# A change to a kernel

A Trainium2 kernel in Tile. Each change is traced through the code before it is run; then its result is given, and at the end why.

## The inputs

From the reference program:

~~~python
D_MODEL = 1024
BATCH = 1
SEQ = 2048
DEPTH = 1
CHUNK = 64
RWKV_HEADS = 16
RWKV_HEAD_DIM = 64
RWKV_WIDTH = RWKV_HEADS * RWKV_HEAD_DIM
DECAY_LORA = 64
ICLR_LORA = 64
S5_GROUPS = 32
S5_GROUP_DIM = 16
S5_WIDTH = S5_GROUPS * S5_GROUP_DIM
S5_STATE = 64
SHIFT_WIDTH = 3 * RWKV_WIDTH + DECAY_LORA + ICLR_LORA
IN_WIDTH = SHIFT_WIDTH + RWKV_WIDTH + 2 * S5_WIDTH + 2 * D_MODEL
SPLIT_POINTS = (SHIFT_WIDTH,
                SHIFT_WIDTH + RWKV_WIDTH,
                SHIFT_WIDTH + RWKV_WIDTH + S5_WIDTH,
                SHIFT_WIDTH + RWKV_WIDTH + 2 * S5_WIDTH,
                SHIFT_WIDTH + RWKV_WIDTH + 2 * S5_WIDTH + D_MODEL)
RWKV_SPLITS = (RWKV_WIDTH, 2 * RWKV_WIDTH, 3 * RWKV_WIDTH, 3 * RWKV_WIDTH + DECAY_LORA)
RMS_EPS = 1e-6
LNX_EPS = 64e-5
DT_MIN = 1e-3
DT_MAX = 1e-1
kernel_name = 'rwkv7_s5_gated_hybrid_block'
_first_inputs = setup_inputs
_narrow_inputs = setup_inputs
~~~

The reference program's inputs, by name, type and shape:

~~~text
x: float32 [1, 2048, 1024]
norm_g: float32 [1, 1024]
w_in: float32 [1, 1024, 7296]
mu_shift: float32 [1, 3200]
w0: float32 [1, 1024]
w_up: float32 [1, 64, 1024]
a0: float32 [1, 1024]
a_up: float32 [1, 64, 1024]
k_k: float32 [1, 1024]
k_a: float32 [1, 1024]
r_k: float32 [1, 16, 64]
lnx_g: float32 [1, 1024]
lnx_b: float32 [1, 1024]
lam_re: float32 [1, 32, 64]
lam_im: float32 [1, 32, 64]
log_dt: float32 [1, 32]
b_re: float32 [1, 32, 64, 16]
b_im: float32 [1, 32, 64, 16]
c_re: float32 [1, 32, 16, 64]
c_im: float32 [1, 32, 16, 64]
d_skip: float32 [1, 32, 16]
w_glu: float32 [1, 512, 1024]
b_glu: float32 [1, 1024]
p_a: float32 [1, 1024, 1024]
p_b: float32 [1, 512, 1024]
w_out: float32 [1, 1024, 1024]
final_g: float32 [1024]
~~~

## The kernel

This version passes the check below. Parts that the changes do not touch are left out, as marked.

~~~python
import math
from contextlib import ExitStack
import concourse.bass as bass
import concourse.tile as tile
from concourse import mybir
from concourse._compat import with_exitstack
from concourse.masks import make_identity
F32 = mybir.dt.float32
F32R = mybir.dt.float32r
AF = mybir.ActivationFunctionType
ALU = mybir.AluOpType
PSUM = bass.MemoryType.PSUM
DRAM = bass.MemoryType.DRAM
P = 128
T = 2048
D = 1024
NP = 8
TB = 512
NTB = T // TB
C = 64
NC = TB // C
G = 32
GB = 4
SC = 8
NCH = T // SC
EH = math.exp(-0.5)
MAGIC = 12582912.0
RATE = 7.1
SETUP = 2
SKIP = ()
SOLVE = 3
# ... lines 32 to 68 left out
):
# ... lines 70 to 74 left out
    const = ctx.enter_context(tc.tile_pool(name="const", bufs=1))
    wp = ctx.enter_context(tc.tile_pool(name="wp", bufs=2))
    psg = ctx.enter_context(tc.tile_pool(name="psg", bufs=2, space=PSUM))
    psm = ctx.enter_context(tc.tile_pool(name="psm", bufs=3, space=PSUM))
    dram = ctx.enter_context(tc.tile_pool(name="dram", bufs=1, space=DRAM))
    def dtile(name, shape):
        return dram.tile(shape, F32, tag=name, name=name)
# ... lines 82 to 89 left out
    def ctile(name, shape, dt=F32):
        return const.tile(shape, dt, tag=name, name=name)
# ... lines 92 to 94 left out
    ones = wp.tile([P, 4, P], F32, tag="raw", name="ones")[:, 0, :]
# ... lines 96 to 115 left out
    prows = wp.tile([P, 4, P], F32, tag="raw", name="prows")[0:101, 0, :]
# ... lines 117 to 123 left out
    pps = psm.tile([P, 512], F32, tag="m", name="pps")
# ... lines 125 to 136 left out
    def mu(i):
        return prm[:, i:i + 1]
    def omm(i):
        return pd[:, i:i + 1]
    def col(base, i, tl=None):
        tl = prm if tl is None else tl
        return tl[:, base + i:base + i + 1]
    def dma_w(src, nk, name):
        raws = []
        for a in range(0, nk, 4):
            raw = wp.tile([P, 4, P], F32, tag="raw", name=f"raw_{name}_{a}")
            pool.dma_start(out=raw, in_=src[a * P:(a + 4) * P, :].rearrange("(k p) c -> p k c", p=P))
            raws.append(raw)
        return raws
    rest_ = []
    def split_later(hi, lo, src):
        act.copy(hi, src)
        rest_.append(lambda: dve.tensor_tensor(out=lo, in0=src, in1=hi.bitcast(F32), op=ALU.subtract))
    def split_w(raw, name, later=False):
        hi = wp.tile([P, 4, P], F32R, tag="whi", bufs=3, name=f"whi_{name}")
        lo = wp.tile([P, 4, P], F32R, tag="wlo", bufs=3, name=f"wlo_{name}")
        (split_later if later else split)(hi, lo, raw)
        return hi, lo
    def load_w(src, nk, name):
        return [split_w(raw, f"{name}_{i}") for i, raw in enumerate(dma_w(src, nk, name))]
    def gemm_g(ps, w, xs, nk, n=2):
        xhi, xlo = xs
        for k in range(nk):
            hi, lo = w[k // 4]
            pe.matmul(ps, hi[:, k % 4, :], xhi[:, k, :], start=(k == 0), stop=False)
            pe.matmul(ps, hi[:, k % 4, :], xlo[:, k, :], start=False, stop=False)
            pe.matmul(ps, lo[:, k % 4, :], xhi[:, k, :], start=False, stop=(k == nk - 1))
            if k % n == n - 1:
                yield 3 * n
    def gemm(ps, w, xs, nk):
        for _ in gemm_g(ps, w, xs, nk):
            pass
    def split(hi, lo, src, scale=None):
        if scale is None:
            act.copy(hi, src)
            dve.tensor_tensor(out=lo, in0=src, in1=hi.bitcast(F32), op=ALU.subtract)
        else:
            act.activation(out=hi, in_=src, func=AF.Copy, scale=scale)
            dve.scalar_tensor_tensor(out=lo, in0=src, scalar=scale, in1=hi.bitcast(F32), op0=ALU.mult, op1=ALU.subtract)
    phr = ctx.enter_context(ExitStack())
    hp = phr.enter_context(tc.tile_pool(name="hp", bufs=2, side="right"))
    ph1 = ExitStack()
    if True:
        one = ph1.enter_context(tc.tile_pool(name="one", bufs=1))
        up = ph1.enter_context(tc.tile_pool(name="up", bufs=2))
        u1 = ph1.enter_context(tc.tile_pool(name="u1", bufs=1))
        sm = ph1.enter_context(tc.tile_pool(name="sm", bufs=3))
        phz = ph1.enter_context(ExitStack())
        zp = phz.enter_context(tc.tile_pool(name="zp", bufs=3))
        pst = ph1.enter_context(tc.tile_pool(name="pst", bufs=2, space=PSUM))
        pso = ph1.enter_context(tc.tile_pool(name="pso", bufs=1, space=PSUM))
        drx = ph1.enter_context(tc.tile_pool(name="drx", bufs=2, space=DRAM))
        carry = one.tile([P, 25], F32, tag="carry", name="carry")
        pool.memset(carry, 0.0)
        ust = one.tile([P, NP, C], F32, tag="ust", name="ust")
        pool.memset(ust, 0.0)
        HS = (slice(0, 64), slice(64, 128))
        def drain(g):
            for _ in g:
                pass
        selr = one.tile([P, 32], F32, tag="selr", name="selr")
        pool.memset(selr, 0.0)
        for h in range(2):
            pool.memset(selr[HS[h], h:h + 1], 1.0)
        onec = one.tile([P, 1], F32, tag="onec", name="onec")
        pool.memset(onec, 1.0)
        def c3(t):
            return t.rearrange("p (c t) -> p c t", t=C)
        H, XW, XA, Z, GT, U = {}, {}, {}, {}, {}, {}
        def phase_a(tb, early):
            hhi = hp.tile([P, 8, TB], F32R, tag="hhi", name=f"hhi{tb}")
            hlo = hp.tile([P, 8, TB], F32R, tag="hlo", name=f"hlo{tb}")
            H[tb] = (hhi, hlo)
            def front(j, xs):
                t0 = tb * TB + j * P
                ss = sm.tile([P, 2], F32, tag="ss", name=f"ss_{tb}_{j}")
                for q in range(2):
                    if early:
                        xf = zp.tile([P, TB], F32, tag="rk"[q], name=f"x_{tb}_{j}_{q}")
                    else:
                        xf = u1.tile([P, TB], F32, tag="xh", bufs=2, name=f"x_{tb}_{j}_{q}")
                    sp.dma_start(out=xf, in_=x[t0:t0 + P, 512 * q:512 * q + 512])
                    xs.append(xf)
                yield
                for q in range(2):
                    junk = psm.tile([P, 512], F32, tag="m", name=f"junk_{tb}_{j}_{q}")
                    act.activation(out=junk, in_=xs[q], func=AF.Square, accum_out=ss[:, q:q + 1])
                dve.tensor_tensor(out=ss[:, 0:1], in0=ss[:, 0:1], in1=ss[:, 1:2], op=ALU.add)
                dve.tensor_scalar(out=ss[:, 0:1], in0=ss[:, 0:1], scalar1=1.0 / D, scalar2=1e-6, op0=ALU.mult, op1=ALU.add)
                pool.tensor_tensor(out=ss[:, 0:1], in0=ss[:, 0:1], in1=mhalf, op=ALU.pow)
                yield
                for q in range(2):
                    dve.tensor_scalar(out=xs[q], in0=xs[q], scalar1=ss[:, 0:1], scalar2=None, op0=ALU.mult)
                yield
            def back(j, xs):
                pss = []
                for q in range(2):
                    ps = psm.tile([P, 4, P], F32, tag="m", name=f"tps_{tb}_{j}_{q}")
                    for i in range(4):
                        pe.transpose(ps[:, i, :], xs[q][:, i * P:(i + 1) * P], ident)
                    pss.append(ps)
                    xv = xs[q].rearrange("p (k c) -> p k c", c=P)
                    dve.tensor_tensor(out=xv, in0=ps, in1=prm[:, 93 + 4 * q:97 + 4 * q].unsqueeze(2).to_broadcast([P, 4, P]), op=ALU.mult)
                for q in range(2):
                    split_later(hhi[:, 4 * q:4 * q + 4, j * P:(j + 1) * P], hlo[:, 4 * q:4 * q + 4, j * P:(j + 1) * P], xs[q].rearrange("p (k c) -> p k c", c=P))
            if early:
                nx = []
                drain(front(0, nx))
                yield
                for j in range(TB // P):
                    cur, nx = nx, []
                    if j + 1 < TB // P:
                        drain(front(j + 1, nx))
                    back(j, cur)
                    settle()
                    yield
            else:
                for j in range(TB // P):
                    cur = []
                    yield from front(j, cur)
                    back(j, cur)
                    yield
        def shift(ps, dst, ci):
            act.activation(out=dst, in_=ps, func=AF.Copy, scale=omm(ci))
            def rest():
                dve.scalar_tensor_tensor(out=dst[:, 1:TB], in0=ps[:, 0:TB - 1], scalar=mu(ci), in1=dst[:, 1:TB], op0=ALU.mult, op1=ALU.add)
                dve.scalar_tensor_tensor(out=dst[:, 0:1], in0=carry[:, ci:ci + 1], scalar=mu(ci), in1=dst[:, 0:1], op0=ALU.mult, op1=ALU.add)
                act.copy(carry[:, ci:ci + 1], ps[:, TB - 1:TB])
            rest_.append(rest)
        late = []
        DONE = dict(r=0, v=0)
        units = [(p, tb) for half in range(2) for p in range(NP) for tb in (2 * half, 2 * half + 1)]
        NU = len(units)
        def flush():
            for _ in range(len(late)):
                late.pop(0)()
        def settle():
            for _ in range(len(rest_)):
                rest_.pop(0)()
        class Job:
            def __init__(self, src, tbs, name, fin):
                self.src, self.tbs, self.name, self.fin = src, tbs, name, fin
                self.raws, self.w, self.bg, self.end, self.pre, self.need = None, [], None, None, None, None
            def dma(self):
                if self.raws is None:
                    self.raws = dma_w(self.src, 8, self.name)
            def split(self, i):
                self.dma()
                while len(self.w) <= i:
                    self.w.append(split_w(self.raws[len(self.w)], f"{self.name}_{len(self.w)}", True))
            def run(self):
                pss = [psg.tile([P, TB], F32, tag="g", name=f"p{self.name}_{tb}") for tb in self.tbs]
                if self.pre:
                    self.pre()
                for a in range(2):
                    self.split(a)
                    hi, lo = self.w[a]
                    for i, tb in enumerate(self.tbs):
                        xhi, xlo = H[tb]
                        ps = pss[i]
                        for k in range(4):
                            kk_ = 4 * a + k
                            pe.matmul(ps, hi[:, k, :], xhi[:, kk_, :], start=(kk_ == 0), stop=False)
                            pe.matmul(ps, hi[:, k, :], xlo[:, kk_, :], start=False, stop=False)
                            pe.matmul(ps, lo[:, k, :], xhi[:, kk_, :], start=False, stop=(kk_ == 7))
                            if k == 1:
                                if self.bg:
                                    next(self.bg, None)
                                yield
                        if a == 1:
                            late.append(lambda tb=tb, ps=ps: self.fin(tb, ps))
                        if self.bg:
                            next(self.bg, None)
                        if self.end and a == 1 and tb == self.tbs[-1]:
                            drain(self.end)
                        yield
        def stream(js):
            js = list(js)
            js[0].split(1)
            settle()
            js[1].dma()
            for i, j in enumerate(js):
                nxt = js[i + 1] if i + 1 < len(js) else None
                nx2 = js[i + 2] if i + 2 < len(js) else None
                while j.need and not j.need():
                    yield 1
                ny = 4 * len(j.tbs)
                for y, _ in enumerate(j.run()):
                    if y == ny // 4 and nxt:
                        nxt.split(0)
                    if y == ny - 2:
                        if nxt:
                            nxt.split(1)
                        if nx2:
                            nx2.dma()
                    flush()
                    yield
                    settle()
            flush()
            settle()
            flush()
            settle()
        def with_bg(js, g, gap):
            def spaced():
                for _ in g:
                    for _ in range(gap):
                        yield
            b = spaced()
            for j in js:
                j.bg = b
            js[-1].end = b
            return js
        def lora(tbs):
            def fin(tb, ps):
                zl = u1.tile([P, TB], F32, tag="sq", bufs=2, name=f"zl{tb}")
                shift(ps, zl, 24)
                XW[tb] = hp.tile([P, TB], F32R, tag="xw", name=f"xw{tb}")
                XA[tb] = hp.tile([P, TB], F32R, tag="xa", name=f"xa{tb}")
                def more():
                    act.activation(out=zl[0:64], in_=zl[0:64], func=AF.Tanh)
                    act.copy(XA[tb][64:128], zl[64:128])
                    act.copy(XW[tb][0:64], zl[0:64])
                    def last():
                        dve.tensor_tensor(out=XA[tb][0:64], in0=zl[64:128], in1=XA[tb][64:128].bitcast(F32), op=ALU.subtract)
                        dve.tensor_tensor(out=XW[tb][64:128], in0=zl[0:64], in1=XW[tb][0:64].bitcast(F32), op=ALU.subtract)
                    rest_.append(last)
                late.append(more)
            j = Job(w_in[:, 3072:3200], tbs, f"lora{tbs[0]}", fin)
            j.need = lambda: tbs[0] < 2 or DONE["r"] > 12 + tbs[0]
            return [j]
        def rkv(p, tbs):
            jobs = []
            for i, key in enumerate(("r", "k", "v")):
                def fin(tb, ps, i=i, key=key):
                    dst = zp.tile([P, TB], F32, tag=key, bufs=4 if key == "v" else 3, name=f"z{key}{tb}_{p}")
                    shift(ps, dst, i * 8 + p)
                    rest_.append(lambda: Z.__setitem__((p, tb, key), dst))
                j = Job(w_in[:, i * D + p * P:i * D + (p + 1) * P], tbs, f"{key}{p}{tbs[0]}", fin)
                last = units.index((p, tbs[-1]))
                j.need = lambda key=key, last=last: last - (4 if key == "v" else 3) < DONE["v" if key == "v" else "r"]
                jobs.append(j)
            return jobs
        base = {"u": 4224, "ga": 3200, "gb": 4736, "ma": 5248, "mb": 6272}
        def extra(kind, i, tbs):
            c0 = base[kind] + i * P
            def fin(tb, ps):
                nm = f"{kind}{i}_{tb}"
                t = u1.tile([P, TB], F32, tag="sq", bufs=2, name="ex" + nm)
                if kind == "gb" or kind == "ga":
                    act.activation(out=t, in_=ps, func=AF.Tanh, scale=0.5)
                    def rest():
                        GA.add((kind, i, tb))
                        dve.scalar_tensor_tensor(out=t, in0=t, scalar=1.0, in1=ps, op0=ALU.add, op1=ALU.mult)
                        pool.dma_start(out=(gb_d if kind == "gb" else ga_d)[tb][i * P:(i + 1) * P, :], in_=t)
                    rest_.append(rest)
                elif kind == "u":
                    tv, pv_ = t.rearrange("p (s c) -> p s c", s=SC), ps.rearrange("p (c s) -> p s c", s=SC)
                    for s in range(SC):
                        act.copy(tv[:, SC - 1 - s, :], pv_[:, s, :])
                    pool.dma_start(out=us_d[i][:, :, tb * 64:(tb + 1) * 64], in_=t.rearrange("p (s c) -> p s c", s=SC))
                else:
                    act.activation(out=t, in_=ps, func=AF.Tanh, scale=0.5)
                    dst = sa_d if kind == "ma" else sb_d
                    pool.dma_start(out=dst[tb][i * P:(i + 1) * P, :], in_=t)
            return Job(w_in[:, c0:c0 + P], tbs, f"{kind}{i}{tbs[0]}", fin)
        SP = {"sg": (u1, "sq", 2), "xh": (u1, "xh", 2)}
        def stile(kind, name):
            pl, tag, n = SP[kind]
            return pl.tile([P, TB], F32, tag=tag, bufs=n, name=name)
        def load_ya(tb):
            hhi = hp.tile([P, 8, TB], F32R, tag="hhi", name=f"yhi{tb}")
            hlo = hp.tile([P, 8, TB], F32R, tag="hlo", name=f"ylo{tb}")
            H[NTB + tb] = (hhi, hlo)
            for k in range(8):
                raw = stile("xh", f"yraw{tb}_{k}")
                sp.dma_start(out=raw, in_=ya_d[tb][k * P:(k + 1) * P, :])
                yield
                split_later(hhi[:, k, :], hlo[:, k, :], raw)
                yield
        def stage_a(m, tbs):
            sgs = {}
            def pre():
                for tb in tbs:
                    sgs[tb] = stile("sg", f"sg{m}_{tb}")
                    sp.dma_start(out=sgs[tb], in_=sa_d[tb][m * P:(m + 1) * P, :])
            def fin(key, ps):
                tb = key - NTB
                dve.scalar_tensor_tensor(out=sgs[tb], in0=sgs[tb], scalar=1.0, in1=ps, op0=ALU.add, op1=ALU.mult)
                sp.dma_start(out=pa_d[tb][m * P:(m + 1) * P, :], in_=sgs[tb])
            j = Job(p_a[:, m * P:(m + 1) * P], tuple(NTB + tb for tb in tbs), f"pa{m}_{tbs[0]}", fin)
            j.pre = pre
            j.need = lambda: DONE["r"] == NU
            return j
        LW = {}
        GA = set()
        def lora_dma(p):
            lraw = wp.tile([P, 2, P], F32, tag="lraw", bufs=1, name=f"lraw_{p}_{len(LW)}")
            for i, src in enumerate((w_up, a_up)):
                for j in range(2):
                    sp.dma_start(out=lraw[64 * j:64 * j + 64, i, :], in_=src[0, :, p * P:(p + 1) * P])
            return lraw
        def lora_w(p, half, lraw):
            n = f"_{p}_{half}"
            lhi = wp.tile([P, 2, P], F32R, tag="lhi", bufs=1, name="lhi" + n)
            llo = wp.tile([P, P], F32R, tag="llo", bufs=1, name="llo" + n)
            act.copy(lhi, lraw)
            for j in range(2):
                dve.tensor_tensor(out=llo[HS[j]], in0=lraw[HS[j], j, :], in1=lhi[HS[j], j, :].bitcast(F32), op=ALU.subtract)
            LW[p, half] = (lhi, llo)
        def prep1(p, tb):
# ... lines 452 to 456 left out
            psi = psm.tile([P, TB], F32, tag="m", name="psi" + n)
            pe.matmul(psi, lhi[:, 1, :], xa, start=True, stop=False)
            pe.matmul(psi, llo[64:128, :], xa[64:128, :], start=False, stop=True)
            th = u1.tile([P, TB], F32, tag="tha", name="tha" + n)
            act.activation(out=th, in_=psi, func=AF.Tanh, bias=col(33, p, pd), scale=0.5)
            psw = psm.tile([P, TB], F32, tag="m", name="psw" + n)
            pe.matmul(psw, lhi[:, 0, :], xw, start=True, stop=False)
            pe.matmul(psw, llo[0:64, :], xw[0:64, :], start=False, stop=True)
            g = u1.tile([P, TB], F32, tag="G", name="G" + n)
# ... lines 466 to 468 left out
            sq = u1.tile([P, TB], F32, tag="sq", bufs=2, name="sq" + n)
            act.activation(out=sq, in_=k, func=AF.Square, scale=col(41, p))
            yield
            kh = u1.tile([P, TB], F32, tag="kh", name="kh" + n)
# ... lines 473 to 476 left out
            eg = u1.tile([P, TB], F32, tag="eG", name="eG" + n)
# ... lines 478 to 481 left out
            pss = psm.tile([P, TB], F32, tag="m", name="pss" + n)
# ... lines 483 to 486 left out
            dd = sm.tile([P, NC], F32, tag="dd", name="dd" + n)
# ... lines 488 to 490 left out
            bk = u1.tile([P, NC, 3, C], F32, tag="BK", name="BK" + n)
# ... lines 492 to 497 left out
            dec = sm.tile([P, NC, 1], F32, tag="dec", name="dec" + n)
            dve.tensor_copy(dec, c3(eg)[:, :, C - 1:C])
            ar = up.tile([P, NC, 2 * C], F32, tag="AR", bufs=3, name="AR" + n)
# ... lines 501 to 507 left out
        def post1(p, tb):
            n = f"_{p}_{tb}"
            u = U[p, tb]
            po = u["po"]
            y = u1.tile([P, TB], F32, tag="y", name="y" + n)
            act.copy(y, po)
            u["y"] = y
        def post1b(p, tb):
            n = f"_{p}_{tb}"
            u = U[p, tb]
            sq = u1.tile([P, TB], F32, tag="ysq", name="ysq" + n)
            act.activation(out=sq, in_=u["y"], func=AF.Square)
            u["ysq"] = sq
            gt = GT[p, tb] = u1.tile([P, TB], F32, tag="gt", name="gt" + n)
            sp.dma_start(out=gt, in_=ga_d[tb][p * P:(p + 1) * P, :])
        def bcast2(dst, src):
            for h in range(2):
                sp.dma_start(out=dst[HS[h]], in_=src[h].partition_broadcast(64))
        def sums(a, b, i):
            ps = psm.tile([P, TB], F32, tag="m", name=f"sums{i}")
# ... lines 528 to 531 left out
            rows = u1.tile([P, TB], F32, tag="ysq", name=f"rows{i}")
            yield
            sd = drx.tile([4, TB], F32, tag="sd", name=f"sd{i}")
            sd2 = drx.tile([2, TB], F32, tag="sd2", name=f"sd2{i}")
# ... lines 536 to 541 left out
            if b:
                cmp_ = sm.tile([P, 8], F32, tag="cmp", name=f"cmp{i}")
                sp.dma_start(out=cmp_, in_=sd[0:2].rearrange("r (a b) -> (r a) b", b=8))
            if a:
                rkb = U[a]["rkb"] = up.tile([P, TB], F32, tag="rkv", bufs=3, name=f"rkb{i}")
                bcast2(rkb, sd[2:4])
            yield
            if b:
# ... lines 550 to 552 left out
                rs = U[b]["rs"] = u1.tile([P, TB], F32, tag="ysq", name=f"rs{i}")
# ... lines 554 to 560 left out
        def post2(p, tb):
            n = f"_{p}_{tb}"
            u = U.pop((p, tb))
            y = u["y"]
            dve.scalar_tensor_tensor(out=y, in0=y, scalar=col(65, p), in1=u["rs"], op0=ALU.mult, op1=ALU.mult)
            yield
            dve.scalar_tensor_tensor(out=y, in0=u["rkv"], scalar=col(73, p), in1=y, op0=ALU.add, op1=ALU.add)
            yield
            dve.scalar_tensor_tensor(out=y, in0=y, scalar=0.5, in1=GT.pop((p, tb)), op0=ALU.mult, op1=ALU.mult)
            sp.dma_start(out=ya_d[tb][p * P:(p + 1) * P, :], in_=y)
            yield
        am = amask.rearrange("p a t -> p (a t)").unsqueeze(1)
        def prep2(p, tb):
# ... lines 574 to 576 left out
            at = up.tile([P, NC, 2, 2 * C], F32, tag="AT", name="AT" + n)
            ld = drx.tile([2, 2, NC, 32, 32], F32, tag="ld", name="ld" + n)
            for c2 in range(NC // 4):
                pas = [psm.tile([P, 4, 2 * C], F32, tag="m", name=f"A{n}_{c2}_{h}") for h in range(2)]
# ... lines 581 to 598 left out
            ix = u1.tile([P, 32, 32], F32, tag="IX", name="IX" + n)
# ... lines 600 to 602 left out
            bt = up.tile([P, NC, 2, C], F32, tag="BT", name="BT" + n)
            for h in range(2):
                pb = psm.tile([P, NC, C], F32, tag="m", name=f"pb{n}_{h}")
# ... lines 606 to 609 left out
            su = up.tile([P, NC, P], F32, tag="SU", name="SU" + n)
            u.update(su=su, at=at, bt=bt)
            pv = psm.tile([P, NC, C], F32, tag="m", name="pv" + n)
# ... lines 613 to 620 left out
            rf = u1.tile([P, 8, 32], F32, tag="RF", name="RF" + n)
            tm = u1.tile([P, 8, 32], F32, tag="TM", name="TM" + n)
# ... lines 623 to 634 left out
            rd = drx.tile([2, 2, NC, 8, 4, 32], F32, tag="rd", name="rd" + n)
# ... lines 636 to 638 left out
            r64 = up.tile([P, NC, C], F32, tag="R64", name="R64" + n)
# ... lines 640 to 648 left out
            t11 = u1.tile([P, NC, 32], F32, tag="TM", name="T11" + n)
            zt = u1.tile([P, NC, 32], F32, tag="RF", name="ZT" + n)
# ... lines 651 to 653 left out
            pz = psm.tile([P, TB], F32, tag="m", name="pz" + n)
# ... lines 655 to 664 left out
            pr = psm.tile([P, TB], F32, tag="m", name="pr" + n)
# ... lines 666 to 673 left out
        def scan(p, tb):
# ... lines 675 to 677 left out
            po = u["po"] = pso.tile([P, TB], F32, tag="o", name="po" + n)
            for c in range(NC):
                dec = decs[:, c, :]
                cur = su[:, c, :]
                px = pst.tile([P, 512], F32, tag="st", name=f"px{n}_{c}")
                for h in range(2):
                    pe.matmul(px[HS[h], 0:C], at[:, c, h, 0:C], cur[:, HS[h]], start=True, stop=True)
                rh = sm.tile([P, C], F32, tag="rh", name=f"rh{n}_{c}")
                dve.tensor_copy(rh, px[:, 0:C])
                us = sm.tile([P, C], F32, tag="us", name=f"us{n}_{c}")
# ... lines 688 to 693 left out
                pu = pst.tile([P, 512], F32, tag="st", name=f"pu{n}_{c}")
# ... lines 695 to 699 left out
                pn = pst.tile([P, 512], F32, tag="st", name=f"pn{n}_{c}")
# ... lines 701 to 713 left out
        MU, AD, SU = ALU.mult, ALU.add, ALU.subtract
        S5 = {}
        def tt(o_, a, b, op):
            dve.tensor_tensor(out=o_, in0=a, in1=b, op=op)
        def ts(o_, a, s1, op0, s2=None, op1=None):
            if op1 is None:
                dve.tensor_scalar(out=o_, in0=a, scalar1=s1, scalar2=None, op0=op0)
            else:
                dve.tensor_scalar(out=o_, in0=a, scalar1=s1, scalar2=s2, op0=op0, op1=op1)
        def s5_setup(s5):
            def st(name, shape=None):
                return s5.tile(shape or [P, G], F32, tag=name, name=name)
            lam = u1.tile([G, 2, 2, C], F32, tag="kh", name="lamrows")
# ... lines 727 to 731 left out
            x1 = u1.tile([P, G, 16], F32, tag="tha", name="x1")
            x2 = u1.tile([P, G, 16], F32, tag="G", name="x2")
            tb3 = u1.tile([P, G, 16], F32, tag="eG", name="tb3")
# ... lines 735 to 737 left out
            for i, s in enumerate((c_re, c_im)):
                cr = u1.tile([P, 4, C], F32, tag=("gt", "ysq")[i], name=f"cl{i}") if False else s5.tile([P, 4, C], F32, tag=f"cl{i}", name=f"cl{i}")
# ... lines 740 to 743 left out
            kd = S5["kd"] = dram.tile([G, 16, 15, 16], F32, tag="kd", name="kd")
# ... lines 745 to 756 left out
            for i, t_ in enumerate((lr, li)):
                ps = psm.tile([P, 512], F32, tag="m", name=f"lamps{i}")
# ... lines 759 to 762 left out
            ki = s5.tile([P, G], mybir.dt.int32, tag="ki", name="ki")
# ... lines 764 to 800 left out
            def cmul(dr, di, ar_, ai_, br_, bi_, tmp):
                tt(dr, ar_, br_, MU)
                tt(tmp, ai_, bi_, MU)
                tt(dr, dr, tmp, SU)
                tt(di, ar_, bi_, MU)
                tt(tmp, ai_, br_, MU)
                tt(di, di, tmp, AD)
            plr = S5["plr"] = st("plr", [P, 9, G])
            pli = S5["pli"] = st("pli", [P, 9, G])
            pool.memset(plr[:, 0, :], 1.0)
            pool.memset(pli[:, 0, :], 0.0)
# ... lines 812 to 815 left out
            for m in (1, 2, 4):
# ... lines 817 to 819 left out
                yield
            rho = S5["rho"] = st("rho")
            tt(rho, mag, mag, MU)
            for _ in range(2):
                tt(rho, rho, rho, MU)
            yield
            HG = G // 2
# ... lines 827 to 833 left out
            def unit(r, i):
                tt(f1, r, r, MU)
                tt(f2, i, i, MU)
                tt(f1, f1, f2, AD)
                ts(f1, f1, -0.5, MU, 1.5, AD)
                tt(r, r, f1, MU)
                tt(i, i, f1, MU)
            e9 = S5["e9"] = st("e9", [P, 9, 2, HG])
            p4 = S5["p4"] = st("p4", [P, 5, 2, HG])
            pool.memset(e9[:, 0, 0, :], 1.0)
            pool.memset(e9[:, 0, 1, :], 0.0)
# ... lines 845 to 883 left out
            yield
            cst1 = S5["cst1"] = st("cst1", [P, G, 16])
            cst2 = S5["cst2"] = st("cst2", [P, G, 16])
            for i, cr in enumerate(crs):
                for a in range(4):
                    ps = psm.tile([P, 512], F32, tag="m", name=f"cps{i}_{a}")
# ... lines 890 to 899 left out
            ts(x2[0:64], x2[0:64], -1.0, MU)
            bst1 = S5["bst1"] = st("bst1", [P, G, 16])
            bst2 = S5["bst2"] = st("bst2", [P, G, 16])
            def bc(f):
                return f.unsqueeze(2).to_broadcast([P, G, 16])
# ... lines 905 to 912 left out
            yield
            dsel = S5["dsel"] = st("dsel", [P, G, 16])
            tt(dsel, hsel.unsqueeze(1).to_broadcast([P, G, 16]), bc(dcol), MU)
            yield
        def s5_run():
            ph2 = ExitStack()
            sb = ph2.enter_context(tc.tile_pool(name="s5b", bufs=2))
            s1 = ph2.enter_context(tc.tile_pool(name="s5c", bufs=1))
            psy = ph2.enter_context(tc.tile_pool(name="psy", bufs=3, space=PSUM))
            SP["sg"] = (sb, "sg", 3)
            SP["xh"] = (sb, "xh", 2)
            kd, plr, pli, rho, e9, p4 = (S5[k] for k in ("kd", "plr", "pli", "rho", "e9", "p4"))
            cst1, cst2, bst1, bst2, dsel = (S5[k] for k in ("cst1", "cst2", "bst1", "bst2", "dsel"))
            NB = G // GB
            CE, CW, TB_ = {}, {}, {}
            def tables_e(B):
                cw = s1.tile([P, 2, GB, NCH + 1], F32, tag="cw", name=f"cw{B}")
                gs = slice(GB * B, GB * B + GB)
                for i in range(2):
                    act.copy(cw[:, i, :, 0:9], e9[:, :, i, gs].rearrange("p m g -> p g m"))
                yield
                m, q = 8, 0
                while m < NCH:
                    lo, nw = cw[:, :, :, 1:m + 1], cw[:, :, :, m + 1:2 * m + 1]
                    shp = [P, 2, GB, m]
                    er = p4[:, q, 0:1, gs].unsqueeze(3).to_broadcast(shp)
                    ei = p4[:, q, 1:2, gs].unsqueeze(3).to_broadcast(shp)
                    tmp = s1.tile([P, 2, GB, NCH // 2], F32, tag="cwt", name=f"cwt{B}_{m}")
                    tt(tmp[:, :, :, 0:m], lo, ei, MU)
                    yield
                    tt(nw, lo, er, MU)
                    yield
                    tt(nw[:, 0], nw[:, 0], tmp[:, 1, :, 0:m], SU)
                    yield
                    tt(nw[:, 1], nw[:, 1], tmp[:, 0, :, 0:m], AD)
                    yield
                    m, q = 2 * m, q + 1
                CW[B] = cw
                yield
            def spread(b):
                ce = CE[b] = sb.tile([P, 2, GB, NCH + 1], F32, tag="ce", name=f"ce{b}")
                for j in range(2):
                    sp.dma_start(out=ce[HS[j]], in_=CW[b // 2][HS[b % 2]])
            def tables_m(b):
                gs = slice(GB * b, GB * b + GB)
                n = f"_{b}"
                shp = [P, GB, 16, SC]
                def pw(t_, lo_):
                    return t_[:, lo_:lo_ + SC, gs].rearrange("p s g -> p g s").unsqueeze(2).to_broadcast(shp)
                def cf(t_):
                    return t_[:, gs, :].unsqueeze(3).to_broadcast(shp)
                def comb(dst, lo_, c_a, c_b):
                    tmp = s1.tile(shp, F32, tag="tmp", name=f"tmp{n}_{lo_}")
                    tt(dst, pw(plr, lo_), cf(c_a), MU)
                    yield
                    tt(tmp, pw(pli, lo_), cf(c_b), MU)
                    yield
                    tt(dst, dst, tmp, AD)
                    yield
                ur_ = sb.tile([P, GB, NCH], F32, tag="uR", name="uR" + n)
                r0 = 64 * (b % 2)
                sp.dma_start(out=ur_, in_=us_d[b // 2][r0:r0 + 64].rearrange("(g h) s c -> (h s) g c", h=16))
                i1 = s1.tile(shp, F32, tag="i1", name="i1" + n)
                yield from comb(i1, 0, bst1, bst2)
                kps = psm.tile([P, GB, 16], F32, tag="m", name="kps" + n)
                for g in range(GB):
                    pe.matmul(kps[:, g, :], i1[:, g].rearrange("p h s -> p (h s)"), cst1[:, GB * b + g, :], start=True, stop=True)
                ps = psm.tile([P, GB, P], F32, tag="m", name="mps" + n)
                for g in range(GB):
                    pe.transpose(ps[:, g, :], i1[:, g].rearrange("p h s -> p (h s)"), ident)
                yield
                m1 = sb.tile([P, GB, P], F32, tag="m1", name="m1" + n)
                m2 = sb.tile([P, GB, P], F32, tag="m2", name="m2" + n)
                act.copy(m1, ps)
                act.copy(m2[:, :, 0:64], ps[:, :, 64:128])
                act.activation(out=m2[:, :, 64:128], in_=ps[:, :, 0:64], func=AF.Copy, scale=-1.0)
                ks = s1.tile([P, GB, 16], F32, tag="ks", name="ks" + n)
                tt(ks, kps, dsel[:, gs, :], AD)
                for g in range(GB):
                    sp.dma_start(out=kd[GB * b + g, :, 7:15, :].rearrange("h s k -> h s k"), in_=ks[:, g, :])
                yield
                tg = s1.tile([P, GB, P], F32, tag="tg", name="tg" + n)
                for s in range(SC):
                    sp.dma_start(
                        out=tg.rearrange("(h s) g x -> s h g x", s=SC)[s],
                        in_=kd[gs, :, s:s + SC, :].rearrange("g h t k -> h g (t k)"))
                o1 = sb.tile(shp, F32, tag="o1", name="o1" + n)
                o2 = sb.tile(shp, F32, tag="o2", name="o2" + n)
                yield from comb(o1, 1, cst1, cst2)
                act.copy(o2[0:64], o1[64:128])
                act.activation(out=o2[64:128], in_=o1[0:64], func=AF.Copy, scale=-1.0)
                yield
                yield
                tk = sb.tile(shp, F32, tag="tk", name="tk" + n)
                act.copy(tk.rearrange("p g k t -> p g t k"), tg.rearrange("p g (t k) -> p g t k", k=16))
                TB_[b] = (ur_, m1, m2, o1, o2, tk)
                yield
            PX, PX2, PY = {}, {}, {}
            def head(j):
                b, g = divmod(j, GB)
                ur_, m1, m2 = TB_[b][:3]
                px = PX[j] = psm.tile([P, 2, NCH], F32, tag="m", name=f"px{j}")
                pe.matmul(px[:, 0, :], m1[:, g, :], ur_[:, g, :], start=True, stop=True)
                pe.matmul(px[:, 1, :], m2[:, g, :], ur_[:, g, :], start=True, stop=True)
            def middle(j):
                b, g = divmod(j, GB)
# ... lines 1019 to 1021 left out
                xa_ = sb.tile([P, NCH], F32, tag="xa", name=f"xa{j}")
                xb_ = sb.tile([P, NCH], F32, tag="xb", name=f"xb{j}")
# ... lines 1024 to 1028 left out
                pp = sb.tile([P, NCH + 1], F32, tag="pp", name=f"pp{j}")
# ... lines 1030 to 1033 left out
                ya_ = sb.tile([P, NCH], F32, tag="ya", name=f"ya{j}")
                yb_ = sb.tile([P, NCH], F32, tag="yb", name=f"yb{j}")
# ... lines 1036 to 1039 left out
            YO = {}
            def tail(j):
                b, g = divmod(j, GB)
                ur_, _, _, o1, o2, tk = TB_[b]
                if j % 2 == 0:
                    PY[j // 2] = psy.tile([P, 2, NCH], F32, tag="y", name=f"py{j}")
                py = PY[j // 2][:, j % 2, :]
                ya_, yb_ = PX2.pop(j)
                pe.matmul(py, tk[:, g].rearrange("p k t -> p (k t)"), ur_[:, g, :], start=True, stop=False)
                pe.matmul(py, o1[:, g].rearrange("p k t -> p (k t)"), ya_, start=False, stop=False)
                pe.matmul(py, o2[:, g].rearrange("p k t -> p (k t)"), yb_, start=False, stop=True)
            def gelu(j):
                b, g = divmod(2 * j, GB)
                y = PY.pop(j)
                q = sb.tile([P, 2, NCH], F32, tag="q", name=f"q{j}")
# ... lines 1055 to 1061 left out
                if g == 0:
                    YO[b] = s1.tile([P, GB, NCH], F32, tag="yo", name=f"yo{b}")
# ... lines 1064 to 1069 left out
            gm = stream(with_bg([stage_a(m, (2,)) for m in range(2)], load_ya(3), 1) + [stage_a(m, (3,)) for m in range(2)]
                        + [stage_a(m, (2, 3)) for m in range(2, 8)])
            ly = load_ya(2)
            te = tables_e(0)
            tm = tables_m(0)
            for _ in range(60):
                next(te, None)
                next(tm, None)
                next(ly, None)
                settle()
            drain(te)
            spread(0)
            drain(tm)
            drain(ly)
            settle()
            head(0)
            gel = []
            credit, rate = 0.0, 84.0 / (G * 5)
            te = tm = none
            for j in range(G + 3):
                b, g = divmod(j, GB)
                if g == 0 and b + 1 < NB:
                    drain(tm)
                    tm = tables_m(b + 1)
                    if b % 2 == 0:
                        spread(b + 1)
                        if b + 2 < NB:
                            te = tables_e(b // 2 + 1)
                if g == 2 and b % 2 and b + 1 < NB:
                    drain(te)
                    spread(b + 1)
                mid = middle(j) if j < G else none
                for step in range(5):
                    next(mid, None)
                    if step == 0 and j + 1 < G:
                        if (j + 1) % GB == 0:
                            drain(tm)
                        head(j + 1)
                    if step == 2 and 1 <= j <= G:
# ... lines 1109 to 1111 left out
                    for _ in range(2):
                        next(te if (step + g) % 2 else tm, None)
                    settle()
                    for q in list(gel):
                        if next(q, 0) == 0:
                            gel.remove(q)
                    credit += rate
                    while credit >= 1:
                        credit -= 1
                        next(gm, None)
            for q in gel:
                drain(q)
            drain(gm)
            ph2.close()
        units = [(p, tb) for half in range(2) for p in range(NP) for tb in (2 * half, 2 * half + 1)]
        NU = len(units)
# ... lines 1128 to 1135 left out
        h0, h1 = (0, 1), (2, 3)
        jobs = []
        it = iter(exs)
        def take(n, tbs):
            return [extra(*next(it), tbs) for _ in range(n)]
        pro = lora(h0) + rkv(0, h0)
        pro2 = take(1, h0) + rkv(1, h0)
        for q, ne in zip(range(2, 8), (4, 4, 4, 5, 4, 4)):
            jobs += take(ne, h0) + rkv(q, h0)
        xs = list(it)
        jobs += [extra(*e, (0,)) for e in xs]
        jobs += with_bg([extra(*e, (1,)) for e in xs], phase_a(2, False), 1)
        jobs += with_bg(lora((2,)) + rkv(0, (2,)), phase_a(3, False), 1) + lora((3,)) + rkv(0, (3,))
        it = iter(exs)
        for q, ne in zip(range(1, 8), (3, 4, 4, 4, 4, 4, 4)):
            jobs += take(ne, h1) + rkv(q, h1)
        xs = list(it)
        ns = 3
        jobs += [extra(*e, h1) for e in xs[:-ns]]
        jobs += [extra(*e, (2,)) for e in xs[-ns:]]
        jobs += with_bg([extra(*e, (3,)) for e in xs[-ns:]], load_ya(0), 1)
        jobs += with_bg([stage_a(m, (0,)) for m in range(4)], load_ya(1), 1)
        jobs += [stage_a(m, (1,)) for m in range(4)] + [stage_a(m, (0, 1)) for m in range(4, 8)]
        with tc.manual_schedule():
            for tb in h0:
                drain(phase_a(tb, True))
            drain(stream(pro))
            gm = stream(pro2 + jobs)
            lora_w(0, 0, lora_dma(0))
            for _ in prep1(*units[0]):
                next(gm)
                next(gm)
            credit = 0.0
            rate = RATE * 4 / 24
            none = iter(())
            for n in range(-1, NU + 1):
# ... lines 1172 to 1178 left out
                if n == NU - 1:
                    phz.close()
                    s5 = phr.enter_context(tc.tile_pool(name="s5", bufs=1, side="right"))
                    setup = s5_setup(s5)
                for slot in range(24):
                    if slot == 0 and b:
                        post1(*b)
                    next(sc, None)
                    if slot == 1 and b:
                        while ("ga", *b) not in GA:
                            next(gm)
                        post1b(*b)
                    if slot >= 1 and slot not in SKIP:
                        next(p2, None)
                    settle()
                    if slot == 3 and (a2 or b):
                        sg = sums(a2, b, f"{n}")
                    if slot in (3, 4, 7, 11):
                        next(sg, None)
                    if a and a[1] % 2 == 0:
                        if slot == 5:
# ... lines 1200 to 1202 left out
                    if slot == P1 and a:
                        while (*a, "v") not in Z:
                            next(gm)
                        p1 = prep1(*a)
                    next(p1, None)
                    if slot >= P2:
                        next(q2, None)
                    if n >= NU - 1:
                        for _ in range(SETUP):
                            next(setup, None)
                    credit += rate
                    while credit >= 1:
                        if next(gm, None):
                            break
                        credit -= 1
                drain(sc)
                drain(p2)
                drain(p1)
                drain(q2)
            drain(setup)
            drain(gm)
            ph1.close()
            s5_run()
    phr.close()
    with ExitStack() as ph3:
        wo = ph3.enter_context(tc.tile_pool(name="wo", bufs=1))
        e2 = ph3.enter_context(tc.tile_pool(name="e2", bufs=2))
        e1 = ph3.enter_context(tc.tile_pool(name="e1", bufs=1))
        pso = ph3.enter_context(tc.tile_pool(name="psout", bufs=1, space=PSUM))
        fgb = wo.tile([P, D], F32, tag="fgb", name="fgb")
        sp.dma_start(out=fgb, in_=final_g.partition_broadcast(P))
        whi = wo.tile([P, 8, D], F32R, tag="wohi", name="wohi")
        wlo = wo.tile([P, 8, D], F32R, tag="wolo", name="wolo")
        for k in range(8):
            raw = e2.tile([P, 8, P], F32, tag="xres", name=f"woraw{k}")
# ... lines 1238 to 1240 left out
        for tb in range(NTB):
            hi = e1.tile([P, 4, TB], F32R, tag="yshi", name=f"yshi{tb}")
            lo = e1.tile([P, 4, TB], F32R, tag="yslo", name=f"yslo{tb}")
            for k in range(4):
                raw = e2.tile([P, TB], F32, tag="sgb", name=f"ysraw{tb}_{k}")
                sp.dma_start(out=raw.rearrange("p (s c) -> p s c", s=SC), in_=ys_d[k][:, :, tb * 64:(tb + 1) * 64])
                split(hi[:, k, :].rearrange("p (c s) -> p c s", s=SC), lo[:, k, :].rearrange("p (c s) -> p c s", s=SC), raw.rearrange("p (s c) -> p c s", s=SC), scale=0.5)
            gb = e1.tile([P, 4, TB], F32, tag="gbl", name=f"gbl{tb}")
            sp.dma_start(out=gb, in_=gb_d[tb].rearrange("(k p) t -> p k t", p=P))
            bhi = e1.tile([P, 4, TB], F32R, tag="ybhi", name=f"ybhi{tb}")
            blo = e1.tile([P, 4, TB], F32R, tag="yblo", name=f"yblo{tb}")
            for m in range(4):
                w = load_w(w_glu[:, 512 + m * P:512 + (m + 1) * P], 4, f"glu2{m}_{tb}")
                ps = psg.tile([P, TB], F32, tag="g", name=f"pg2{m}_{tb}")
                gemm(ps, w, (hi, lo), 4)
                th = e2.tile([P, TB], F32, tag="gth", name=f"g2th{m}_{tb}")
# ... lines 1257 to 1259 left out
                ps = psg.tile([P, TB], F32, tag="g", name=f"pg1{m}_{tb}")
# ... lines 1261 to 1263 left out
            mhi = e1.tile([P, 8, TB], F32R, tag="mhi", name=f"mhi{tb}")
            mlo = e1.tile([P, 8, TB], F32R, tag="mlo", name=f"mlo{tb}")
            for m in range(8):
                w = load_w(p_b[:, m * P:(m + 1) * P], 4, f"pb{m}_{tb}")
                ps = psg.tile([P, TB], F32, tag="g", name=f"ppb{m}_{tb}")
                gemm(ps, w, (bhi, blo), 4)
                sg = e2.tile([P, TB], F32, tag="sgb", name=f"sgb{m}_{tb}")
                sp.dma_start(out=sg, in_=sb_d[tb][m * P:(m + 1) * P, :])
                pa = e2.tile([P, TB], F32, tag="pal", name=f"pal{m}_{tb}")
# ... lines 1273 to 1276 left out
            for j in range(TB // P):
                t0 = tb * TB + j * P
                js = slice(j * P, (j + 1) * P)
                xt = e2.tile([P, D], F32, tag="xres", name=f"xres{tb}_{j}")
                sp.dma_start(out=xt, in_=x[t0:t0 + P, :])
                for q in range(2):
                    ps = pso.tile([P, TB], F32, tag=f"out{q}", name=f"pout{tb}_{j}_{q}")
# ... lines 1284 to 1289 left out
                sq = e2.tile([P, D], F32, tag="osq", name=f"osq{tb}_{j}")
                ss = e2.tile([P, 1], F32, tag="oss", name=f"oss{tb}_{j}")
# ... lines 1292 to 1296 left out
_INS = ['x', 'norm_g', 'w_in', 'mu_shift', 'w0', 'w_up', 'a0', 'a_up', 'k_k', 'k_a', 'r_k', 'lnx_g', 'lnx_b',
        'lam_re', 'lam_im', 'log_dt', 'b_re', 'b_im', 'c_re', 'c_im', 'd_skip', 'w_glu', 'b_glu', 'p_a', 'p_b',
        'w_out', 'final_g']
_OUTS = [((1, 2048, 1024), 'float32')]
def kernel(**inputs):
# ... lines 1302 to 1308 left out
    for name in _INS:
        a = _np.ascontiguousarray(inputs[name])
        arrays[f"in_{name}_dram"] = a
        args.append(nc.dram_tensor(f"in_{name}_dram", a.shape, _mybir.dt.from_np(a.dtype), kind="ExternalInput").ap())
    for i, (shape, dtype) in enumerate(_OUTS):
        dt = _mybir.dt.from_np(_np.dtype(dtype))
        args.append(nc.dram_tensor(f"out_{i}_dram", shape, dt, kind="ExternalOutput").ap())
# ... lines 1316 to 1321 left out
~~~

## The check

Each version is built for the chip and then run in the instruction-level simulator with its race detector on. The run must end, and the outputs must be finite and agree with the reference within bounds. A version can fail by a data race, a semaphore race, a deadlock, NaN or inf, wrong values, a read of memory that it has not written, or a refusal by the build. The simulator fills memory that was never written with NaN and refuses most reads of bytes that still belong to an earlier tile. Tile gives a tile its slot at its first write; tiles of one tag take their slots in the order in which the code first writes them, while other ready work may be reordered; a deadlock over slots is found when the kernel is built. The race detector takes semaphore waits and drains, with what follows from them, as order. Queue order serves between TensorE's matmuls and transposes, except in the row-tile case below; on another engine it does not order a compute instruction's write after an earlier compute instruction's read, whatever the distance. It also counts as data races, when nothing orders them, two engines on one PSUM bank and 32-partition quadrant, reads included; two matmuls from different row tiles of one tiling mode into one bank and quadrant; and two Pool instructions in which different Q7 cores both read or both write the same 16 partitions, the cores being counted from each operand's start partition. A wait on an engine's compute instruction covers its earlier compute instructions. Most reads of SBUF or PSUM bytes last written under another tensor's name are refused, padding included.

## Change 1, to the kernel above

~~~diff
--- before.py
+++ after.py
@@ -25,7 +25,7 @@
 NCH = T // SC
 EH = math.exp(-0.5)
 MAGIC = 12582912.0
-RATE = 7.1
+RATE = 6.9
 SETUP = 2
 SKIP = ()
 SOLVE = 3
@@ -313,7 +313,8 @@
                         if self.bg:
                             next(self.bg, None)
                         if self.end and a == 1 and tb == self.tbs[-1]:
-                            drain(self.end)
+                            for _ in self.end:
+                                settle()
                         yield
         def stream(js):
             js = list(js)
@@ -324,6 +325,8 @@
                 nxt = js[i + 1] if i + 1 < len(js) else None
                 nx2 = js[i + 2] if i + 2 < len(js) else None
                 while j.need and not j.need():
+                    flush()
+                    settle()
                     yield 1
                 ny = 4 * len(j.tbs)
                 for y, _ in enumerate(j.run()):
@@ -914,7 +917,7 @@
             dsel = S5["dsel"] = st("dsel", [P, G, 16])
             tt(dsel, hsel.unsqueeze(1).to_broadcast([P, G, 16]), bc(dcol), MU)
             yield
-        def s5_run():
+        def s5_run(gm):
             ph2 = ExitStack()
             sb = ph2.enter_context(tc.tile_pool(name="s5b", bufs=2))
             s1 = ph2.enter_context(tc.tile_pool(name="s5c", bufs=1))
@@ -1067,24 +1070,22 @@
                     sp.dma_start(out=ys_d[b // 2][r0:r0 + 64].rearrange("(g h) s c -> (h s) g c", h=16), in_=YO.pop(b))
                 yield
             none = iter(())
-            gm = stream(with_bg([stage_a(m, (2,)) for m in range(2)], load_ya(3), 1) + [stage_a(m, (3,)) for m in range(2)]
-                        + [stage_a(m, (2, 3)) for m in range(2, 8)])
-            ly = load_ya(2)
             te = tables_e(0)
             tm = tables_m(0)
-            for _ in range(60):
+            for i in range(36):
                 next(te, None)
-                next(tm, None)
-                next(ly, None)
+                if i % 2:
+                    next(tm, None)
                 settle()
+                if i % 2:
+                    next(gm)
             drain(te)
             spread(0)
             drain(tm)
-            drain(ly)
             settle()
             head(0)
             gel = []
-            credit, rate = 0.0, 84.0 / (G * 5)
+            credit, rate = 0.0, 78.0 / (G * 5)
             te = tm = none
             for j in range(G + 3):
                 b, g = divmod(j, GB)
@@ -1154,8 +1155,12 @@
         jobs += [extra(*e, h1) for e in xs[:-ns]]
         jobs += [extra(*e, (2,)) for e in xs[-ns:]]
         jobs += with_bg([extra(*e, (3,)) for e in xs[-ns:]], load_ya(0), 1)
-        jobs += with_bg([stage_a(m, (0,)) for m in range(4)], load_ya(1), 1)
-        jobs += [stage_a(m, (1,)) for m in range(4)] + [stage_a(m, (0, 1)) for m in range(4, 8)]
+        jobs += with_bg([stage_a(m, (0,)) for m in range(8)], load_ya(1), 1)
+        late_jobs = [stage_a(m, (1,)) for m in range(8)]
+        late_jobs[0].need = lambda: "go" in S5
+        jobs += with_bg(late_jobs, load_ya(2), 1)
+        jobs += with_bg([stage_a(m, (2,)) for m in range(8)], load_ya(3), 1)
+        jobs += [stage_a(m, (3,)) for m in range(8)]
         with tc.manual_schedule():
             for tb in h0:
                 drain(phase_a(tb, True))
@@ -1220,9 +1225,11 @@
                 drain(p1)
                 drain(q2)
             drain(setup)
-            drain(gm)
+            while not next(gm):
+                pass
             ph1.close()
-            s5_run()
+            S5["go"] = True
+            s5_run(gm)
     phr.close()
     with ExitStack() as ph3:
         wo = ph3.enter_context(tc.tile_pool(name="wo", bufs=1))
~~~

### Trace

**Step 1. Hunks in order.**
- `RATE` 7.1 → 6.9: pace of the projection stream in the main loop, 1.183 → 1.15 stream steps per slot.
- `Job.run`: `drain(self.end)` becomes `for _ in self.end: settle()`; touches `rest_` and the `xh` slots.
- `stream`: the need-wait now does `flush()`, `settle()` before `yield 1`.
- `s5_run(gm)`: takes the outer stream; its own `gm` and `ly` go. Prelude is 36 trips, with `tm` and `gm` on odd trips; rate 84 → 78.
- Job list: `stage_a` as 8 single-block jobs for each tb 0..3, with `load_ya(1)`, `(2)`, `(3)` in the background; `late_jobs[0].need` is `"go" in S5`.
- End: `while not next(gm)`, `ph1.close()`, `S5["go"] = True`, `s5_run(gm)`.

**Step 2. RATE.** Can a slower stream leave a consumer without its producer, or spin? The consumer forces it: `while (*a, "v") not in Z: next(gm)` and `while ("ga", *b) not in GA: next(gm)`. A spin needs a job whose `need` is false during that loop. Except for that of `late_jobs[0]`, `need` reads only `DONE`, which moves with unit position, not with `RATE`. In the earlier version the same jobs had been issued by the same point with `DONE` no larger, so their needs hold there. The lines that set `DONE` are left out, yet this comparison uses only that they belong to the unit loop. No spin arises.

Interleaving on `sq` (2 slots) shifts too. A `ga` or `gb` `extra` tile's last reader sits in `rest_`, emptied at the next resume of the stream or the next slot's `settle()`. For `zl`, `more` comes at the next `flush`, `last` at the next `settle`; another job's `fin` is four steps away. One `prep1` `sq` between fits the second slot.

**Step 3. `settle` inside the end loop.** Does it run a closure too early? `rest_` then holds subtractions, or the rest of earlier fins, whose first halves are already issued. The job's own `fin` is in `late`, not `rest_`. With `load_ya`, each raw's subtraction is issued before a later `xh` write. Nothing is out of order.

**Step 4. `flush` in the need-wait.** The delicate case is the lora job. Its last step: `flush` runs `fin`, which queues the shift rest and appends `more` (the loop count was taken before the append). After the yield, `settle` does the shift rest. Next, the need-wait: `flush` runs `more`, `settle` runs `last`. That is the required order, and a second trip finds both lists empty.

**Step 5. Stopping at "go".** A running job makes `stream` yield `None`; only the wait gives 1. So `while not next(gm)` stops at the first unmet need. Could an earlier `stage_a` stop it? Their need is `DONE["r"] == NU`, which the earlier `drain(gm)` also required to finish. If the main loop already reached the gate, `if next(gm, None): break` handles the 1, and the later loop leaves after one call. The earlier jobs are therefore all issued.

What remains in ph1 pools at `ph1.close()`? `sgs` of job (7, tb 0) came from `u1`; its `fin` is appended before the last yield and flushed. `load_ya(1)` needs about 17 background calls; eight jobs give 32, so it ends in the fifth job, and the end loop covers the rest. The wait's `flush`/`settle` empties both lists. `late_jobs[0]` has been split and `late_jobs[1]` loaded, but into `wp`, which stays open. `pre` and `pss` belong to `run`, not started. `load_ya(2)` is a generator not yet begun, so its `hp` tiles and raws do not exist yet.

**Step 6. Resumption in `s5_run`.** `SP["sg"]` and `SP["xh"]` are set to `sb` before the first `next(gm)`, and `stile` reads `SP` at call time. So job (0, tb 1) takes `sg` from `sb`, never from the closed `u1`. `S5["go"]` precedes the call; the extra key is not among those unpacked.

**Step 7. Prelude counts.** `tables_e`: 1 + 5·4 + 1 = 22 yields, under 36. `tables_m`: 3 + 1 + 1 + 3 + 2 + 1 = 11, under 18 odd trips. Stream: 24 jobs × 4 = 96 steps; 18 in the prelude leave 78, the new rate's constant. `next(gm)` without a default cannot reach the end. `spread(0)` follows `drain(te)`, so `CW[0]` exists.

**Step 8. hp slots, 2 each for `hhi` and `hlo`.** Written order is yhi0, yhi1, yhi2, yhi3.
- yhi1 takes block 3's place; block 3's last extra is issued earlier.
- yhi2 takes yhi0's place, first written in late job 0 at k = 1, after all tb 0 jobs.
- yhi3 takes yhi1's place, first written in job (0, tb 2), after all tb 1 jobs.

Readers: tb 2 jobs look up `H[6]`, set and fully loaded during the tb 1 jobs; tb 3 jobs look up `H[7]`, loaded during tb 2. The DRAM sources `ya_d[2]`, `ya_d[3]` are written by `post2`, whose generators are drained before `s5_run`. `ya_d[0]` is read no earlier than the last extras, after half 1's rkv jobs, and a slower stream only moves that later.

**Step 9. Weight slots with single-block jobs.** ny = 4: `nxt.split(0)` at y = 1 makes three `whi` live. `nxt.split(1)` at y = 2 wants the place of the current a = 0 weights; their twelve matmuls were all issued by y = 1. Then `nx2.dma()` reuses `raw` while one subtraction is in `rest_`; the Pool queue DMA waits on a VectorE instruction issued at the next settle, which does not stand behind that DMA. No cycle forms.

**Step 10. PSUM.** Jobs use `psg` (2 banks), one tile each; `fin` is issued before the next job's matmul. `psm` 3, `psy` 3 and `psg` 2 make 8 banks; the stream takes no `psm`, so `kps` and `mps` in the prelude are undisturbed. The Trainium skill says that two engines in one bank and quadrant collide; separate tiles occupy separate banks, and Tile orders `fin` after its matmuls. No pool or tag grows, so SBUF stays as it was.

**Step 11. Values and end.** All 8 × 4 `pa_d` blocks get written: m 0..7 for each tb, once. `drain(gm)` comes before `ph2.close()`, and `stream`'s closing flushes empty the lists before `phr.close()`. Each `sa_d` block has its extra ahead of it in the job order.

**Step 12. Weighing.** No fault was found. The riskiest new access is the stream continuing across `ph1.close()`: `stile` would touch a closed pool, but `SP["sg"] = (sb, "sg", 3)` and the gate at `late_jobs[0].need` close it. Residual risk lies in the shifted interleaving over left-out lines of `prep1`, `sums` and `middle`. The forecast is a pass.

Verdict before the run: it passes the check (chance of passing: 84 in 100).

### Result

The version passed the check.

## Why change 1 passed

A near version deadlocked:

~~~text
DeadlockException: Deadlock detected!
Tile yraw0_7_24026 (needed by I-24027, InstDMACopy from kernel.py::419) is waiting for a slot of tag 'xh' of pool 'u1' (bufs=2); all of that tag's slots are held by yraw0_5_23971, yraw0_6_24023.
Tile sums30_24117 (needed by I-24118, InstMatmult from kernel.py::531) is waiting for a slot of tag 'm' of pool 'psm' (bufs=3); all of that tag's slots are held by A_7_3_1_0_24039, A_7_3_1_1_24040, pb_7_3_0_24105.
If the tiles on a line above must be live at the same time, raise bufs= for their tag or give some of them another tag.
  line 1322, in kernel: with _tile.TileContext(nc) as tc:
~~~

From that version to this one:

~~~diff
--- before.py
+++ after.py
@@ -314,5 +314,6 @@
                             next(self.bg, None)
                         if self.end and a == 1 and tb == self.tbs[-1]:
-                            drain(self.end)
+                            for _ in self.end:
+                                settle()
                         yield
         def stream(js):
~~~

The place most likely to break was the end loop in `Job.run`. `load_ya(0)` has 16 yields; its three `extra` jobs make 4 background calls each, 12 in all, so the rest runs at the last job's end. Call 12 has just queued the subtraction of `yraw0_5` in `rest_`.

With `drain(self.end)`, `yraw0_6` is loaded and queued too, then the DMA of `yraw0_7` is issued: both `xh` slots still have readers that no line has issued. That is exactly the message's `yraw0_5`, `yraw0_6` list. `split_later` also issues the `act.copy` of `yraw0_7` at once, so ScalarE waits behind that DMA. Likely the pending subtractions then landed on VectorE behind work that needs ScalarE, closing the cycle; the `psm` line, with `sums30` waiting on `A_7_3` and `pb_7_3_0`, fits, but those lines are partly left out.

`for _ in self.end: settle()` issues `yraw0_5`'s subtraction before `yraw0_7`'s DMA. The rule, from code and message: where a write that reuses a slot is issued before the slot's last reader, nothing ahead of that reader may wait on work behind that write; issuing the reader first, as here, rules this out. The starting kernel had `drain` too; likely its `RATE` of 7.1 put that point elsewhere among the units.

On a chip. No chip run of this version is shown, and a pass in the simulator leaves that open.

The trace in hindsight. The forecast was right, but the deciding place got little. Step 3 asked only whether `settle` runs closures too early, not what `drain` left unissued. Its "each raw's subtraction is issued before a later xh write" is false: `yraw0_6`'s DMA is issued while `yraw0_5`'s subtraction is pending; what holds is that it precedes `yraw0_7`'s, the write that reuses the slot.

Step 8's "first written in late job 0 at k = 1" is false: that call only starts the raw DMA, and the second call, after the a = 0 matmuls, writes yhi2. The slot order stands.

Step 2 checked spins but not that the new `RATE` moves the end loop among the units; its `DONE` lines are left out. The pass settles step 12's interleaving doubt.

To carry over. When a generator that defers a tile's last reader to a list is drained in one go, count the tiles whose readers are still in the list against the tag's `bufs`, and check that the list is emptied before the write that reuses a slot, above all when a rate change moves the drain among other work.
